# A change to a kernel

A Trainium2 kernel in Tile. Each change is traced through the code before it is run; then its result is given, and at the end why.

## The inputs

From the reference program:

~~~python
D_MODEL = 1024
BATCH = 1
SEQ = 256
DEPTH = 2
HEAD_DIM = 64
N_Q_HEADS = 8
N_KV_HEADS = 2
GQA_GROUPS = N_Q_HEADS // N_KV_HEADS
WINDOW = 128
BLOCK = 128
ATTN_WIDTH = N_Q_HEADS * HEAD_DIM
KV_WIDTH = N_KV_HEADS * HEAD_DIM
POOL_WINDOWS = (2, 4, 8, 16)
N_POOL_GROUPS = len(POOL_WINDOWS)
POOL_WIDTH = D_MODEL - ATTN_WIDTH
POOL_GROUP = POOL_WIDTH // N_POOL_GROUPS
AB_IN_WIDTH = ATTN_WIDTH + 2 * KV_WIDTH + POOL_WIDTH
AB_OUT_WIDTH = ATTN_WIDTH + POOL_WIDTH
RWKV_HEAD = 64
RWKV_HEADS = D_MODEL // RWKV_HEAD
DECAY_LORA = 64
AAA_LORA = 64
GATE_LORA = 128
N_SHIFT_MIX = 6
D_FF = 2816
N_A_LAYERS = (DEPTH + 1) // 2
N_C_LAYERS = DEPTH // 2
RMS_EPS = 1e-6
GN_EPS = 64e-5
kernel_name = "hybrid_swa_pool_rwkv7_macaron"
~~~

The reference program's inputs, by name, type and shape:

~~~text
x: float32 [1, 256, 1024]
ffn_norm: float32 [2, 2, 1024]
ffn_w_gate: float32 [2, 2, 1024, 2816]
ffn_w_up: float32 [2, 2, 1024, 2816]
ffn_w_down: float32 [2, 2, 2816, 1024]
ab_norm: float32 [1, 1024]
ab_w_in: float32 [1, 1024, 1280]
q_norm: float32 [1, 64]
k_norm: float32 [1, 64]
attn_sinks: float32 [1, 8]
pool_w: float32 [1, 4, 128, 128]
pool_scale: float32 [1, 512]
ab_w_out: float32 [1, 1024, 1024]
c_norm: float32 [1, 1024]
c_mu: float32 [1, 6, 1024]
c_w_r: float32 [1, 1024, 1024]
c_w_k: float32 [1, 1024, 1024]
c_w_v: float32 [1, 1024, 1024]
c_w0: float32 [1, 1024]
c_w1: float32 [1, 1024, 64]
c_w2: float32 [1, 64, 1024]
c_a0: float32 [1, 1024]
c_a1: float32 [1, 1024, 64]
c_a2: float32 [1, 64, 1024]
c_g1: float32 [1, 1024, 128]
c_g2: float32 [1, 128, 1024]
c_k_k: float32 [1, 1024]
c_k_a: float32 [1, 1024]
c_r_k: float32 [1, 16, 64]
c_lnx_w: float32 [1, 1024]
c_lnx_b: float32 [1, 1024]
c_w_o: float32 [1, 1024, 1024]
~~~

## The kernel

This version passes the check below.

~~~python
import math
from contextlib import ExitStack
import numpy as np
import concourse.bass as bass
import concourse.tile as tile
from concourse import mybir
F32 = mybir.dt.float32
F32R = mybir.dt.float32r
AF = mybir.ActivationFunctionType
ALU = mybir.AluOpType
AX = mybir.AxisListType
PSUM = bass.MemoryType.PSUM
D = 1024
KT = 8
FF = 2816
NG = 11
C = 64
POOL_EVERY = 100
POOL_C = 2
LAG = 1
PRE = 2
RAW = 6
RING = 3
BIG = 8
TAIL = 3
HEAD = 5
LEVELS = (16, 32)
B = 16
EM05 = math.exp(-0.5)
POOL_WINDOWS = (2, 4, 8, 16)
def shape_constants():
    f = np.float32
    out = {}
    out["ident"] = np.eye(128, dtype=f)
    slopes = 2.0 ** (-8.0 * np.arange(1, 9) / 8)
    qi = np.arange(128)[:, None]
    kj = np.arange(256)[None, :]
    dist = qi - kj + 128
    ok = (dist >= 0) & (dist < 128)
    out["alibi"] = np.stack([np.where(ok, -s * dist, -1e30) for s in slopes], 1).astype(f)
    band = np.zeros((128, 4, 2, 128), f)
    edge = np.zeros((128, 4, 16), f)
    t = np.arange(128)
    for g, w in enumerate(POOL_WINDOWS):
        d = t[None, :] - t[:, None]
        inside = (d >= 0) & (d < w)
        for h in range(2):
            count = np.minimum(t + 1 + 128 * h, w)
            band[:, g, h, :] = inside / count[None, :] - np.eye(128)
        d = t[None, :16] + 128 - t[:, None]
        edge[:, g, :] = ((d >= 0) & (d < w)) / w
    out["band"] = band
    out["edge"] = edge
    s = np.arange(128)[:, None]
    tt = np.arange(128)[None, :]
    same = (s // C) == (tt // C)
    mid = (tt // C) * C + C // 2 - 1
    tri = np.where(same & (s <= tt) & (s > mid), 1.0, 0.0) - np.where(same & (s > tt) & (s <= mid), 1.0, 0.0)
    before = np.zeros((128, 2), f)
    for c in range(2):
        before[c * C:c * C + C // 2, c] = -0.5 * EM05
    out["tri"] = np.concatenate([(0.5 * EM05 * tri).astype(f), before], 1)
    row = np.arange(128)
    si = row[:, None] % C
    ti = np.arange(C)[None, :]
    blk = (row[:, None, None] // C) == np.arange(2)[None, :, None]
    su = si < ti
    iu = si <= ti
    out["centre"] = (np.eye(128) - (row[:, None] // C == row[None, :] // C) / 64.0).astype(f)
    out["m_bd"] = (su[:, None, :] & blk).astype(f)
    out["m_si"] = np.concatenate([su, iu], 1).astype(f)
    out["m_lo"] = np.stack([(si // m % 2 == 1) & (ti // m == si // m - 1) for m in LEVELS], 1).astype(f)
    return out
def lay_out(inp):
    a = {k: np.asarray(v) for k, v in inp.items()}
    o = dict(shape_constants())
    o["x"] = a["x"].reshape(2, 128, D)
    gate = a["ffn_w_gate"].reshape(4, KT // 2, 2, 128, NG, 256)
    up = a["ffn_w_up"].reshape(4, KT // 2, 2, 128, NG, 256)
    gu = np.stack([gate, up], 0)
    o["w_gu"] = np.ascontiguousarray(gu.transpose(1, 5, 2, 4, 3, 0, 6)).reshape(4, NG, 4, 128, 1024)
    o["w_dn"] = np.ascontiguousarray(a["ffn_w_down"]).reshape(4, NG, 2, 128, 1024)
    o["gain"] = np.concatenate([a["ffn_norm"].reshape(4, D), a["ab_norm"], a["c_norm"]], 0)
    w_in = a["ab_w_in"][0]
    qp = np.stack([w_in[:, :512], w_in[:, 768:]], 0).reshape(2, 4, 2, 128, 512)
    o["w_qp"] = np.ascontiguousarray(qp.transpose(0, 1, 3, 2, 4)).reshape(2, 4, 128, 1024)
    kv = w_in[:, 512:768].reshape(2, 4, 128, 256)
    o["w_kv"] = np.ascontiguousarray(kv.transpose(0, 2, 1, 3)).reshape(2, 128, 1024)
    def by_column(w):
        w = w.reshape(-1, 4, 2, 128, 2, 512).transpose(0, 4, 1, 3, 2, 5)
        return np.ascontiguousarray(w).reshape(-1, 2, 4, 128, 1024)
    o["w_out"] = by_column(a["ab_w_out"])
    o["qk_gain"] = np.stack([np.tile(a["q_norm"][0], 2), np.tile(a["k_norm"][0], 2)], 1)
    o["sinks"] = a["attn_sinks"]
    o["pool_w"] = np.ascontiguousarray(a["pool_w"][0].transpose(1, 0, 2))
    o["pool_scale"] = np.ascontiguousarray(a["pool_scale"][0].reshape(4, 128).T)
    w3 = np.stack([a["c_w_k"][0], a["c_w_r"][0], a["c_w_v"][0], a["c_w_o"][0]], 0)
    o["w_rkvo"] = by_column(w3)
    o["mu"] = np.ascontiguousarray(a["c_mu"][0].reshape(6, 8, 128).transpose(2, 0, 1))
    l1 = np.concatenate([a["c_w1"][0], a["c_a1"][0]], 1).reshape(8, 128, 128)
    o["lora_wa"] = np.ascontiguousarray(l1.transpose(1, 0, 2)).reshape(128, 1024)
    o["lora_g"] = np.ascontiguousarray(a["c_g1"][0].reshape(8, 128, 128).transpose(1, 0, 2)).reshape(128, 1024)
    z = np.zeros((63, D), np.float32)
    o["lora_w2"] = np.concatenate([a["c_w2"][0], a["c_w0"], z], 0)
    o["lora_a2"] = np.concatenate([a["c_a2"][0], a["c_a0"], z], 0)
    o["lora_g2"] = a["c_g2"][0]
    o["chan"] = np.stack([a["c_k_k"][0], a["c_k_a"][0], a["c_r_k"][0].reshape(D), a["c_lnx_w"][0], a["c_lnx_b"][0]], 0)
    return {k: np.ascontiguousarray(v) for k, v in o.items()}
def bc(ap, axis, n):
    a = ap.unsqueeze(axis)
    shape = list(a.shape)
    shape[axis] = n
    return a.broadcast_to(shape)
class Trunk:
    def __init__(self, ctx, tc, A, out, dbg=None):
        self.tc, self.nc, self.A, self.out, self.dbg = tc, tc.nc, A, out, dbg
        self.nsplit = 0
        nc = self.nc
        P = lambda name, **k: ctx.enter_context(tc.tile_pool(name=name, **k))
        self.keep = P("keep", bufs=1)
        self.ring = P("ring", bufs=4)
        self.act = P("act", bufs=2)
        self.one = P("one", bufs=1)
        self.small = P("small", bufs=2)
        self.ps = P("ps", bufs=2, space=PSUM)
        self.dram = P("dram", bufs=2, space=bass.MemoryType.DRAM)
        self.constants()
    def mixer_pool(self, name):
        self.mix = ExitStack()
        self.mx = self.mix.enter_context(self.tc.tile_pool(name=name, bufs=1))
        self.msmall = self.mix.enter_context(self.tc.tile_pool(name=name + "s", bufs=2))
    def mixer_free(self):
        self.mix.close()
    def const(self, name, shape, src=None, eng=None, pool=None):
        t = (pool or self.keep).tile(shape, F32, name=name)
        (eng or self.nc.scalar).dma_start(out=t, in_=src if src is not None else self.A[name])
        return t
    def constants(self):
        nc, A = self.nc, self.A
        self.X = []
        for h in range(2):
            t = self.keep.tile([128, D], F32, name=f"x{h}")
            nc.sync.dma_start(out=t, in_=A["x"][h])
            self.X.append(t)
        self.ident = self.const("ident", [128, 128])
        self.mhalf = self.keep.tile([128, 8], F32, name="mhalf")
        nc.gpsimd.memset(self.mhalf, -0.5)
    def raw(self, src):
        t = self.ring.tile([128, 1024], F32, name="raw", bufs=RAW)
        self.nc.sync.dma_start(out=t, in_=src)
        return t
    def split(self, src):
        nc = self.nc
        raw = self.raw(src)
        ring, bufs = self.rings[self.nsplit % len(self.rings)]
        hi = ring.tile([128, 1024], F32R, name="whi", bufs=bufs)
        lo = ring.tile([128, 1024], F32R, name="wlo", bufs=bufs)
        nc.scalar.copy(out=hi, in_=raw)
        self.nsplit += 1
        if self.nsplit % self.pool_every == 0:
            nc.gpsimd.tensor_tensor(out=lo, in0=raw, in1=hi.bitcast(F32), op=ALU.subtract)
        else:
            nc.vector.tensor_tensor(out=lo, in0=raw, in1=hi.bitcast(F32), op=ALU.subtract)
        return hi, lo
    def mm3(self, out, xh, xl, wh, wl, start, stop):
        mm = self.nc.tensor.matmul
        mm(out, xh, wh, start=start, stop=False)
        mm(out, xh, wl, start=False, stop=False)
        mm(out, xl, wh, start=False, stop=stop)
    def rstd(self, ss, n, scale, eps, name, clamp=None):
        nc = self.nc
        r = (self.small if n == 1 else self.msmall).tile([128, n], F32, name=name)
        if clamp is None:
            nc.gpsimd.tensor_scalar(out=r, in0=ss, scalar1=scale, scalar2=eps, op0=ALU.mult, op1=ALU.add)
        else:
            nc.vector.tensor_scalar(out=r, in0=ss, scalar1=clamp, scalar2=None, op0=ALU.max)
        nc.gpsimd.tensor_tensor(out=r, in0=r, in1=self.mhalf[:, :n], op=ALU.pow)
        return r
    def norm_T(self, h, gi, consume):
        nc = self.nc
        ss = self.small.tile([128, 2], F32, name="ss")
        hn = []
        for b in range(2):
            hn.append(self.one.tile([128, 512], F32, name="hn", bufs=3))
            nc.scalar.activation(out=hn[b], in_=self.X[h][:, b * 512:(b + 1) * 512], func=AF.Square,
                                 accum_out=ss[:, b:b + 1])
        nc.gpsimd.tensor_tensor(out=ss[:, 0:1], in0=ss[:, 0:1], in1=ss[:, 1:2], op=ALU.add)
        r = self.rstd(ss[:, 0:1], 1, 1.0 / D, 1e-6, "rs")
        for b in range(2):
            s = slice(b * 512, (b + 1) * 512)
            gain = self.row(self.A["gain"][gi, s], "gain")
            nc.vector.scalar_tensor_tensor(out=hn[b], in0=self.X[h][:, s], scalar=r, in1=gain,
                                           op0=ALU.mult, op1=ALU.mult)
            ps = self.ps.tile([128, 4, 128], F32, name=f"acc{h}{b}", bufs=1)
            for i in range(4):
                nc.tensor.transpose(ps[:, i, :], hn[b][:, i * 128:(i + 1) * 128], self.ident)
            consume(b, ps)
    def xt_tiles(self, h):
        def part(n):
            t = [self.one.tile([128, 4, 128], F32R, name=f"{n}{h}{b}") for b in range(2)]
            f = lambda k: t[k // 4][:, k % 4, :]
            f.tiles = t
            return f
        return part("xh"), part("xl")
    def hilo(self, src, hi, lo):
        self.nc.scalar.copy(out=hi, in_=src)
        self.nc.vector.tensor_tensor(out=lo, in0=src, in1=hi.bitcast(F32), op=ALU.subtract)
    def norm_split(self, h, gi):
        xh, xl = self.xt_tiles(h)
        def consume(b, ps):
            self.hilo(ps, xh.tiles[b], xl.tiles[b])
        self.norm_T(h, gi, consume)
        return xh, xl
    def acc_tile(self, h):
        return [self.ps.tile([128, 512], F32, name=f"acc{h}{c}", bufs=1) for c in range(2)]
    def ffn_begin(self, st, h, f):
        st[h] = dict(f=f, x=self.norm_split(h, f), acc=None, n=0)
    def ffn_weights(self, f, g):
        A = self.A
        return ([self.split(A["w_gu"][f, g, p]) for p in range(4)],
                [self.split(A["w_dn"][f, g, p]) for p in range(2)])
    def ffn_unit(self, st, h, w):
        nc = self.nc
        wgu, wdn = w
        s_ = st[h]
        xh, xl = s_["x"]
        gu = self.ps.tile([128, 512], F32, name="gu")
        for k in range(KT):
            wh, wl = wgu[k // 2]
            s = slice(k % 2 * 512, k % 2 * 512 + 512)
            self.mm3(gu, xh(k), xl(k), wh[:, s], wl[:, s], k == 0, k == KT - 1)
        t = self.act.tile([128, 256], F32, name="t")
        nc.scalar.activation(out=t, in_=gu[:, :256], func=AF.Tanh, scale=0.5)
        nc.vector.scalar_tensor_tensor(out=t, in0=t, scalar=1.0, in1=gu[:, :256], op0=ALU.add, op1=ALU.mult)
        nc.vector.tensor_tensor(out=t, in0=t, in1=gu[:, 256:], op=ALU.mult)
        ps = self.ps.tile([128, 2, 128], F32, name="tp", bufs=1)
        for j in range(2):
            nc.tensor.transpose(ps[:, j, :], t[:, j * 128:(j + 1) * 128], self.ident)
        ah = self.act.tile([128, 2, 128], F32R, name="ah")
        al = self.act.tile([128, 2, 128], F32R, name="al")
        self.hilo(ps, ah, al)
        if s_["acc"] is None:
            s_["acc"] = self.acc_tile(h)
        n = s_["n"]
        for j in range(2):
            wh, wl = wdn[j]
            for c in range(2):
                s = slice(c * 512, (c + 1) * 512)
                self.mm3(s_["acc"][c], ah[:, j, :], al[:, j, :], wh[:, s], wl[:, s],
                         n == 0 and j == 0, n == NG - 1 and j == 1)
        s_["n"] += 1
    def ffn_end(self, st, h):
        nc = self.nc
        assert st[h]["n"] == NG
        for c in range(2):
            s = slice(c * 512, (c + 1) * 512)
            nc.vector.scalar_tensor_tensor(out=self.X[h][:, s], in0=st[h]["acc"][c], scalar=0.25,
                                           in1=self.X[h][:, s], op0=ALU.mult, op1=ALU.add)
    def add_acc(self, h, acc):
        for c in range(2):
            s = slice(c * 512, (c + 1) * 512)
            self.nc.vector.tensor_tensor(out=self.X[h][:, s], in0=acc[c], in1=self.X[h][:, s], op=ALU.add)
    def project(self, src, xs, accs, done=None):
        for c in range(2):
            for p in range(4):
                wh, wl = self.split(src[c, p])
                for (xh, xl), acc in zip(xs, accs):
                    for j in range(2):
                        k, s = 2 * p + j, slice(j * 512, (j + 1) * 512)
                        self.mm3(acc[c], xh(k), xl(k), wh[:, s], wl[:, s], k == 0, k == 7)
            if done:
                done(c)
    def ab_setup(self):
        nc, A = self.nc, self.A
        s = self.ab = {}
        self.mixer_pool("ab")
        s["kbd"] = self.mx.tile([128, 2, 2, 256], F32, name="kbd")
        nc.gpsimd.memset(s["kbd"], 0.0)
        s["qkg"] = self.const("qk_gain", [128, 2], pool=self.mx)
        s["sink"] = self.mx.tile([128, 8], F32, name="sink")
        nc.scalar.dma_start(out=s["sink"], in_=A["sinks"][0].partition_broadcast(128))
        s["ps"] = self.const("pool_scale", [128, 4], pool=self.mx)
        s["edge"] = self.const("edge", [128, 4, 16], pool=self.mx)
        s["v"] = [self.mx.tile([128, 2, 64], F32, name=f"v{h}") for h in range(2)]
        s["p"] = [self.mx.tile([128, 512], F32, name=f"p{h}") for h in range(2)]
    def ab_in(self, halves):
        nc, A = self.nc, self.A
        st = {}
        for h in halves:
            st[h] = dict(x=self.norm_split(h, 4), acc=self.acc_tile(h))
        for c in range(2):
            for p in range(4):
                wh, wl = self.split(A["w_qp"][c, p])
                for h in halves:
                    xh, xl = st[h]["x"]
                    for j in range(2):
                        k, s = 2 * p + j, slice(j * 512, (j + 1) * 512)
                        self.mm3(st[h]["acc"][c], xh(k), xl(k),
                                 wh[:, s], wl[:, s], k == 0, k == 7)
        for h in halves:
            st[h]["kv"] = self.ps.tile([128, 256], F32, name="gu")
        for p in range(2):
            wh, wl = self.split(A["w_kv"][p])
            for h in halves:
                xh, xl = st[h]["x"]
                for j in range(4):
                    k, s = 4 * p + j, slice(j * 256, (j + 1) * 256)
                    self.mm3(st[h]["kv"], xh(k), xl(k), wh[:, s], wl[:, s], k == 0, k == 7)
        return st
    def ab_mix(self, h, st):
        nc, A, ab = self.nc, self.A, self.ab
        acc, kv = st["acc"], st["kv"]
        one, small = self.mx, self.msmall
        v, pz, kbd = ab["v"][h], ab["p"][h], ab["kbd"]
        bank = self.banks(("ms", f"acc{h}0"))
        tk = small.tile([128, 128], F32, name="tk", bufs=1)
        nc.scalar.activation(out=tk, in_=kv[:, :128], func=AF.Square)
        sk = small.tile([128, 2], F32, name="sk")
        nc.vector.tensor_reduce(out=sk, in_=tk.rearrange("p (a b) -> p a b", a=2), axis=AX.X, op=ALU.add)
        rk = self.rstd(sk, 2, 1.0 / 64, 1e-6, "rk")
        kd = one.tile([128, 2, 2, 64], F32, name="kd")
        nc.vector.tensor_tensor(out=kd, in0=bc(kv[:, :128].rearrange("p (a b) -> p a b", a=2), 2, 2),
                                in1=bc(bc(rk, 2, 2), 3, 64), op=ALU.mult)
        nc.scalar.copy(out=v, in_=kv[:, 128:].rearrange("p (a b) -> p a b", a=2))
        kps = bank([128, 2, 128])
        for a in range(2):
            nc.tensor.transpose(kps[:, a, :], kd[:, a].rearrange("p a b -> p (a b)"), self.ident)
        for b in range(2):
            r = slice(64 * b, 64 * b + 64)
            nc.scalar.activation(out=kbd[r, :, b, 128 * h:128 * h + 128], in_=kps[r], func=AF.Copy,
                                 scale=ab["qkg"][r, 1:2])
        tq = one.tile([128, 512], F32, name="tq")
        nc.scalar.activation(out=tq, in_=acc[0], func=AF.Square)
        sq = small.tile([128, 8], F32, name="sq")
        nc.vector.tensor_reduce(out=sq, in_=tq.rearrange("p (a b) -> p a b", a=8), axis=AX.X, op=ALU.add)
        rq = self.rstd(sq, 8, 1.0 / 64, 1e-6, "rq")
        nc.vector.tensor_tensor(out=tq.rearrange("p (a b) -> p a b", a=8),
                                in0=acc[0].rearrange("p (a b) -> p a b", a=8), in1=bc(rq, 2, 64), op=ALU.mult)
        qps = bank([128, 4, 128])
        for i in range(4):
            nc.tensor.transpose(qps[:, i, :], tq[:, i * 128:(i + 1) * 128], self.ident)
        qT = one.tile([128, 4, 128], F32, name="qT")
        nc.scalar.activation(out=qT, in_=qps, func=AF.Copy, scale=ab["qkg"][:, 0:1])
        nc.scalar.copy(out=pz, in_=acc[1])
        k0 = 0 if h else 128
        nk = 256 - k0
        s = one.tile([128, 8, nk], F32, name="s")
        mx = small.tile([128, 8], F32, name="mx")
        for i in range(4):
            bias = one.tile([128, 2, nk], F32, name="bias", bufs=2)
            nc.scalar.dma_start(out=bias, in_=A["alibi"][:, 2 * i:2 * i + 2, k0:])
            sps = bank([128, 2, nk])
            nc.tensor.matmul(sps, qT[:, i, :], kbd[:, i // 2, :, 0:nk], start=True, stop=True)
            nc.vector.scalar_tensor_tensor(out=s[:, 2 * i:2 * i + 2, :], in0=sps, scalar=0.125, in1=bias,
                                           op0=ALU.mult, op1=ALU.add)
            nc.vector.tensor_reduce(out=mx[:, 2 * i:2 * i + 2], in_=s[:, 2 * i:2 * i + 2, :], axis=AX.X, op=ALU.max)
        nc.vector.tensor_tensor(out=mx, in0=mx, in1=ab["sink"], op=ALU.max)
        nm = small.tile([128, 8], F32, name="nm")
        nc.vector.tensor_scalar(out=nm, in0=mx, scalar1=-1.0, scalar2=None, op0=ALU.mult)
        es = small.tile([128, 8], F32, name="es")
        nc.vector.tensor_tensor(out=es, in0=ab["sink"], in1=mx, op=ALU.subtract)
        nc.scalar.activation(out=es, in_=es, func=AF.Exp)
        den = small.tile([128, 8], F32, name="den")
        for i in range(8):
            nc.scalar.activation(out=s[:, i, :], in_=s[:, i, :], func=AF.Exp, bias=nm[:, i:i + 1],
                                 accum_out=den[:, i:i + 1])
        nc.vector.tensor_tensor(out=den, in0=den, in1=es, op=ALU.add)
        rden = small.tile([128, 8], F32, name="rden")
        nc.vector.reciprocal(out=rden, in_=den)
        nb = nk // 128
        pT = one.tile([128, nb, 8, 128], F32, name="pT")
        for b in range(nb):
            for q in range(2):
                tp = bank([128, 4, 128])
                for i in range(4):
                    nc.tensor.transpose(tp[:, i, :], s[:, 4 * q + i, b * 128:(b + 1) * 128], self.ident)
                if q:
                    nc.scalar.copy(out=pT[:, b, 4 * q:4 * q + 4, :], in_=tp)
                else:
                    nc.vector.tensor_copy(out=pT[:, b, 4 * q:4 * q + 4, :], in_=tp)
        ops = bank([128, 8, 64])
        for i in range(8):
            for b in range(nb):
                vv = ab["v"][h - nb + 1 + b]
                nc.tensor.matmul(ops[:, i, :], pT[:, b, i, :], vv[:, i // 4, :], start=b == 0, stop=b == nb - 1)
        o = one.tile([128, 512], F32, name="tq")
        nc.vector.tensor_tensor(out=o.rearrange("p (a b) -> p a b", a=8), in0=ops, in1=bc(rden, 2, 64), op=ALU.mult)
        mh, ml = self.xt_tiles(h)
        tp = bank([128, 4, 128])
        for i in range(4):
            nc.tensor.transpose(tp[:, i, :], o[:, i * 128:(i + 1) * 128], self.ident)
        self.hilo(tp, mh.tiles[0], ml.tiles[0])
        band = one.tile([128, 4, 128], F32, name="band")
        nc.scalar.dma_start(out=band, in_=A["band"][:, :, h, :])
        pw = one.tile([128, 4, 128], F32, name="pw")
        nc.scalar.dma_start(out=pw, in_=A["pool_w"])
        pp = bank([128, 4, 128])
        for g in range(4):
            cs = slice(g * 128, (g + 1) * 128)
            nc.tensor.matmul(pp[:, g, :], pz[:, cs], band[:, g, :], start=True, stop=h == 0)
            if h:
                nc.tensor.matmul(pp[:, g, 0:16], ab["p"][0][:, cs], ab["edge"][:, g, :], start=False, stop=True)
        mp = one.tile([128, 4, 128], F32, name="mp")
        nc.scalar.copy(out=mp, in_=pp)
        po = bank([128, 4, 128])
        for g in range(4):
            nc.tensor.matmul(po[:, g, :], pw[:, g, :], mp[:, g, :], start=True, stop=True)
        nc.vector.tensor_tensor(out=mp, in0=po, in1=bc(ab["ps"], 2, 128), op=ALU.mult)
        self.hilo(mp, mh.tiles[1], ml.tiles[1])
        return mh, ml
    def ab_out(self, halves, xs):
        accs = [self.acc_tile(h) for h in halves]
        self.project(self.A["w_out"][0], xs, accs)
        for h, acc in zip(halves, accs):
            self.add_acc(h, acc)
    def c_setup(self):
        nc, A = self.nc, self.A
        s = self.cs = {}
        self.mixer_pool("c")
        s["mu"] = self.const("mu", [128, 6, 8], pool=self.mx)
        for n, shp in (("tri", [128, 130]), ("m_bd", [128, 2, 64]), ("centre", [128, 128]), ("m_si", [128, 128]), ("m_lo", [128, 2, 64])):
            s[n] = self.const(n, shp, pool=self.mx)
        s["hprev"] = self.mx.tile([128, 8], F32, name="hprev")
        nc.gpsimd.memset(s["hprev"], 0.0)
        for n in ("bd0", "bd1"):
            s[n] = self.mx.tile([128, 8, 2, 128], F32, name=n)
            nc.gpsimd.memset(s[n], 0.0)
        for n in ("ubd", "sbd"):
            s[n] = [self.mx.tile([128, 2, 128], F32, name=f"{n}{i}") for i in range(2)]
            for t in s[n]:
                nc.gpsimd.memset(t, 0.0)
        s["S"] = self.mx.tile([128, 8, 64], F32, name="S")
        s["XL"] = self.mx.tile([128, B, B], F32, name="XL")
        nc.gpsimd.memset(s["XL"], 0.0)
        nc.gpsimd.memset(s["XL"].rearrange("p a b -> p (a b)")[:, ::B + 1], 1.0)
        for n in ("lw", "la"):
            s[n] = self.mx.tile([128, 128], F32, name=n)
            nc.gpsimd.memset(s[n], 0.0)
            nc.gpsimd.memset(s[n][64:65, :], 1.0)
    def c_in(self, h):
        nc, A, cs, one = self.nc, self.A, self.cs, self.mx
        st = {}
        hT = one.tile([128, 8, 129], F32, name="hT")
        nc.gpsimd.tensor_copy(out=hT[:, :, 0:1], in_=cs["hprev"].unsqueeze(2))
        def consume(b, ps):
            nc.scalar.copy(out=hT[:, 4 * b:4 * b + 4, 1:129], in_=ps)
        self.norm_T(h, 5, consume)
        nc.gpsimd.tensor_copy(out=cs["hprev"].unsqueeze(2), in_=hT[:, :, 128:129])
        xx = one.tile([128, 8, 128], F32, name="xx")
        nc.vector.tensor_tensor(out=xx, in0=hT[:, :, 0:128], in1=hT[:, :, 1:129], op=ALU.subtract)
        def lerp(i, b):
            xi = self.one.tile([128, 512], F32, name="hn", bufs=3).rearrange("p (a b) -> p a b", a=4)
            for k in range(4):
                nc.vector.scalar_tensor_tensor(out=xi[:, k, :], in0=xx[:, 4 * b + k, :],
                                               scalar=cs["mu"][:, i, 4 * b + k:4 * b + k + 1],
                                               in1=hT[:, 4 * b + k, 1:129], op0=ALU.mult, op1=ALU.add)
            return xi
        def lora1(l1, i, cols):
            ps = self.ps.tile([128, 128], F32, name=f"acc{h}0", bufs=1)
            for b in range(2):
                xi = lerp(i, b)
                for k in range(4):
                    nc.tensor.matmul(ps[:cols.stop - cols.start], l1[:, 4 * b + k, cols], xi[:, k, :],
                                     start=b == 0 and k == 0, stop=b == 1 and k == 3)
            return ps
        l1 = self.raw(A["lora_wa"]).rearrange("p (k c) -> p k c", k=8)
        for n, i, col, func in (("lw", 1, 0, AF.Tanh), ("la", 4, 64, AF.Copy)):
            ps = lora1(l1, i, slice(col, col + 64))
            nc.scalar.activation(out=cs[n][:64], in_=ps[:64], func=func)
        for j, (n, i) in enumerate((("k", 2), ("r", 0), ("v", 3))):
            xh, xl = self.xt_tiles(h)
            for b in range(2):
                self.hilo(lerp(i, b), xh.tiles[b], xl.tiles[b])
            acc = self.acc_tile(h)
            t = st[n] = one.tile([128, D], F32, name="c_" + n)
            self.project(A["w_rkvo"][j], [(xh, xl)], [acc],
                         lambda c: nc.scalar.activation(out=t[:, c * 512:(c + 1) * 512], in_=acc[c], func=AF.Copy,
                                                        scale=-1.0 if n == "v" else 1.0))
        g1 = self.raw(A["lora_g"]).rearrange("p (k c) -> p k c", k=8)
        ps = lora1(g1, 5, slice(0, 128))
        sg = one.tile([128, 128], F32, name="sg")
        nc.scalar.activation(out=sg, in_=ps, func=AF.Tanh, scale=0.5)
        nc.vector.tensor_scalar(out=sg, in0=sg, scalar1=0.5, scalar2=0.5, op0=ALU.mult, op1=ALU.add)
        st["sg"] = sg
        return st
    def lora2(self, n, G):
        t = self.mx.tile([128, 512], F32, name="l2", bufs=2)
        self.nc.sync.dma_start(out=t, in_=self.A[n][:, G * 512:(G + 1) * 512])
        return t
    def row(self, src, name="row"):
        t = self.one.tile([128, 512], F32, name=name, bufs=2 if name == "row" else 1)
        self.nc.scalar.dma_start(out=t, in_=src.partition_broadcast(128))
        return t
    def chan(self, i, G):
        return self.row(self.A["chan"][i, G * 512:(G + 1) * 512])
    def banks(self, names):
        turn = [0]
        def bank(shape):
            turn[0] += 1
            n = names[turn[0] % len(names)]
            return self.ps.tile(shape, F32, name=n, bufs=1)
        return bank
    def pool_mult(self, out, a, b):
        self.nc.gpsimd.tensor_tensor(out=out, in0=a, in1=b, op=ALU.mult)
    def tmp(self):
        return self.mx.tile([128, 512], F32, name="tmp", bufs=4)
    def turn(self, bank, src, n=4):
        ps = bank([128, n, 128])
        for i in range(n):
            self.nc.tensor.transpose(ps[:, i, :], src[:, i, :], self.ident)
        return ps
    def c_core(self, h, st):
        one = self.mx
        bank = st["bank"] = self.banks(("ms", f"acc{h}0", f"acc{h}1"))
        for n, shp in (("AR", [128, 8, 2, 128]), ("KK", [128, 8, 2, 192]), ("BB", [128, 8, 2, 128])):
            st[n] = one.tile(shp, F32, name=n)
        st["abt"] = one.tile([128, 8, 2, 2, 64], F32, name="abt")
        st["Pe"] = self.msmall.tile([128, 8, 2, 2], F32, name="Pe", bufs=2)
        for G in range(2):
            self.c_prep(h, G, st)
            self.c_gram(h, G, st)
        nc, cs = self.nc, self.cs
        v5 = st["v"].rearrange("p (a b c) -> p a b c", a=8, b=2)
        for c in range(2):
            for b in range(2):
                rs = slice(64 * b, 64 * b + 64)
                nc.scalar.dma_start(out=cs["bd1"][rs, :, c, rs], in_=v5[64 * c:64 * c + 64, :, b, :])
        for G in range(2):
            col = slice(G * 512, (G + 1) * 512)
            nc.gpsimd.tensor_tensor(out=st["v"][:, col].rearrange("p (a b) -> p a b", a=8),
                                    in0=st["v"][:, col].rearrange("p (a b) -> p a b", a=8),
                                    in1=bc(st[f"bs{G}"], 2, 64), op=ALU.mult)
        self.c_inverse(h, st)
        st["yT"] = one.tile([128, 8, 2, 64], F32, name="abt")
        for c in range(2):
            for q in range(4):
                self.c_chunk(h, c, q, st)
        for G in range(2):
            self.c_post(h, G, st)
    def c_prep(self, h, G, st):
        nc, A, cs, one, small, tmp, bank = self.nc, self.A, self.cs, self.mx, self.msmall, self.tmp, st["bank"]
        T = nc.vector.tensor_tensor
        col = slice(G * 512, (G + 1) * 512)
        h8 = lambda t: t.rearrange("p (a b) -> p a b", a=8)
        g4 = lambda t: t.rearrange("p (a b) -> p a b", a=4)
        r, k = (st[n][:, col] for n in "rk")
        zw = bank([128, 512])
        nc.tensor.matmul(zw, cs["lw"], self.lora2("lora_w2", G), start=True, stop=True)
        lw = tmp()
        nc.scalar.activation(out=lw, in_=zw, func=AF.Tanh, scale=0.5)
        nc.scalar.activation(out=lw, in_=lw, func=AF.Copy, bias=1.0)
        za = bank([128, 512])
        nc.tensor.matmul(za, cs["la"], self.lora2("lora_a2", G), start=True, stop=True)
        ta = tmp()
        nc.scalar.activation(out=ta, in_=za, func=AF.Tanh, scale=0.5)
        Pt = one.tile([128, 4, 2, 65], F32, name="Pt")
        Pi = one.tile([128, 4, 128], F32, name="Pi")
        Pe = st["Pe"][:, 4 * G:4 * G + 4]
        for e in range(2):
            a = slice(2 * e, 2 * e + 2)
            cps = bank([128, 2, 130])
            for i in range(2):
                nc.tensor.matmul(cps[:, i, :], lw[:, (2 * e + i) * 128:(2 * e + i + 1) * 128], cs["tri"],
                                 start=True, stop=True)
            cv = cps[:, :, :128].rearrange("p a (c t) -> p a c t", c=2)
            nc.scalar.activation(out=Pt[:, a, :, 1:65], in_=cv, func=AF.Exp, scale=-1.0)
            nc.scalar.activation(out=Pt[:, a, :, 0], in_=cps[:, :, 128:130], func=AF.Exp, scale=-1.0)
            nc.scalar.activation(out=Pi[:, a], in_=cps[:, :, :128], func=AF.Exp)
            nc.scalar.activation(out=Pe[:, a, :, 0], in_=cps[:, :, 128:130], func=AF.Exp)
        nc.gpsimd.tensor_copy(out=Pe[:, :, :, 1], in_=Pt[:, :, :, 64])
        kk = tmp()
        self.pool_mult(kk, k, self.chan(0, G))
        sq = tmp()
        nc.scalar.activation(out=sq, in_=kk, func=AF.Square)
        ssk = small.tile([128, 8], F32, name="ssk")
        nc.vector.tensor_reduce(out=ssk, in_=h8(sq), axis=AX.X, op=ALU.add)
        rsk = self.rstd(ssk, 8, None, None, "rsk", clamp=1e-24)
        nc.vector.tensor_scalar(out=rsk, in0=rsk, scalar1=-1.0, scalar2=None, op0=ALU.mult)
        T(out=h8(kk), in0=h8(kk), in1=bc(rsk, 2, 64), op=ALU.mult)
        pk = lambda ps: ps.rearrange("p a (c t) -> p a c t", c=2)
        AR = st["AR"][:, 4 * G:4 * G + 4]
        pkk = self.turn(bank, g4(kk))
        T(out=AR[:, :, :, 0:64], in0=pk(pkk), in1=Pt[:, :, :, 0:64], op=ALU.mult)
        pr = self.turn(bank, g4(r))
        T(out=AR[:, :, :, 64:128], in0=pk(pr), in1=Pt[:, :, :, 1:65], op=ALU.mult)
        nc.scalar.activation(out=ta, in_=ta, func=AF.Copy, scale=-0.5, bias=-0.5)
        b = tmp()
        self.pool_mult(b, kk, ta)
        nc.vector.scalar_tensor_tensor(out=ta, in0=ta, scalar=1.0, in1=self.chan(1, G), op0=ALU.add, op1=ALU.mult)
        nc.vector.scalar_tensor_tensor(out=ta, in0=ta, scalar=-1.0, in1=k, op0=ALU.add, op1=ALU.mult)
        for src, dst in ((b, "bd0"), (ta, "bd1")):
            ps = self.turn(bank, g4(src))
            for rs in (slice(0, 64), slice(64, 128)):
                T(out=cs[dst][rs, 4 * G:4 * G + 4, :, rs], in0=pk(ps)[rs], in1=pk(Pi)[rs], op=ALU.mult)
        sq = tmp()
        self.pool_mult(sq, r, self.chan(2, G))
        self.pool_mult(sq, sq, ta)
        bs = st[f"bs{G}"] = small.tile([128, 8], F32, name=f"bs{G}", bufs=1)
        nc.vector.tensor_reduce(out=bs, in_=h8(sq), axis=AX.X, op=ALU.add)
    def c_gram(self, h, G, st):
        nc, cs, bank = self.nc, self.cs, st["bank"]
        T = nc.vector.tensor_tensor
        g = slice(4 * G, 4 * G + 4)
        AR, KK, BB, abt = st["AR"], st["KK"], st["BB"], st["abt"]
        for c in range(2):
            gp = bank([128, 4, 128])
            for i in range(4):
                nc.tensor.matmul(gp[:, i, :], cs["bd0"][:, 4 * G + i, c, :], AR[:, 4 * G + i, c, :],
                                 start=True, stop=True)
            T(out=abt[:, g, c], in0=bc(gp[:, :, 0:64], 2, 2), in1=bc(cs["m_bd"], 1, 4), op=ALU.mult)
            T(out=BB[:, g, c, 0:64], in0=gp[:, :, 64:128], in1=bc(cs["m_si"][:, 64:128], 1, 4), op=ALU.mult)
            gp = bank([128, 4, 128])
            for i in range(4):
                nc.tensor.matmul(gp[:, i, :], cs["bd1"][:, 4 * G + i, c, :], AR[:, 4 * G + i, c, :],
                                 start=True, stop=True)
            T(out=KK[:, g, c, 0:128], in0=gp, in1=bc(cs["m_si"], 1, 4), op=ALU.mult)
            if h == 1 and c == 1:
                continue
            for n, dst, o in (("bd0", BB, 64), ("bd1", KK, 128)):
                ps = self.turn(bank, cs[n][:, g, c])
                for rs in (slice(0, 64), slice(64, 128)):
                    nc.scalar.copy(out=dst[rs, g, c, o:o + 64], in_=ps[rs, :, rs])
    def c_inverse(self, h, st):
        nc, cs, one, bank = self.nc, self.cs, self.mx, st["bank"]
        T = nc.vector.tensor_tensor
        abt, XL, xtbd = st["abt"], cs["XL"], cs["bd0"]
        n = C // B
        ds = self.dram.tile([2 * n, 16, B, B], F32, name="ds")
        a5 = abt.rearrange("p a c b t -> p (a c) b t")
        for i in range(2 * n):
            b, k = divmod(i, n)
            (nc.sync, nc.scalar)[i % 2].dma_start(out=ds[i].rearrange("g s t -> s g t"),
                                                  in_=a5[B * i:B * i + B, :, b, B * k:B * k + B])
        L = self.tmp()[:, :B * B].rearrange("p (a b) -> p a b", a=B)
        nc.sync.dma_start(out=L, in_=ds.rearrange("i g s t -> (i g) s t"))
        H = B // 2
        L4, X4 = (t.rearrange("p (d a) b -> p d a b", d=2) for t in (L, XL))
        for t in range(1, H):
            pr = self.tmp().rearrange("p (a b c) -> p a b c", a=H, b=H)
            for d in range(2):
                o = d * H
                T(out=pr[:, d, :t, :t], in0=bc(L[:, o:o + t, o + t], 1, t),
                  in1=XL[:, o:o + t, o:o + t].rearrange("p s i -> p i s"), op=ALU.mult)
            for d in range(2):
                o = d * H
                nc.vector.tensor_reduce(out=XL[:, o + t, o:o + t], in_=pr[:, d, :t, :t], axis=AX.X, op=ALU.add)
        pr = self.tmp().rearrange("p (a b c) -> p a b c", a=H, b=H)
        Z = one.tile([128, H, H], F32, name="Z")
        T(out=pr, in0=bc(L[:, 0:H, H:].rearrange("p s t -> p t s"), 2, H),
          in1=bc(XL[:, 0:H, 0:H].rearrange("p s i -> p i s"), 1, H), op=ALU.mult)
        nc.vector.tensor_reduce(out=Z, in_=pr, axis=AX.X, op=ALU.add)
        pr = self.tmp().rearrange("p (a b c) -> p a b c", a=H, b=H)
        T(out=pr, in0=bc(XL[:, H:, H:], 2, H), in1=bc(Z.rearrange("p u i -> p i u"), 1, H), op=ALU.mult)
        nc.vector.tensor_reduce(out=XL[:, H:, 0:H], in_=pr, axis=AX.X, op=ALU.add)
        dx = self.dram.tile([2 * n, 16, B, B], F32, name="dx")
        nc.sync.dma_start(out=dx.rearrange("i g t s -> (i g) t s"), in_=XL)
        X = one.tile([128, 8, 2, 2, 64], F32, name="X")
        nc.gpsimd.memset(X, 0.0)
        x5 = X.rearrange("p a c d s -> p (a c) d s")
        for i in range(2 * n):
            k = i % n
            (nc.sync, nc.scalar)[i % 2].dma_start(out=x5[B * i:B * i + B, :, 0, B * k:B * k + B],
                                                  in_=dx[i].rearrange("g t s -> t g s"))
        def turned(G, c):
            tp = bank([128, 4, 128])
            for i in range(4):
                nc.tensor.transpose(tp[:, i, :], X[:, 4 * G + i, c].rearrange("p a t -> p (a t)"), self.ident)
            for rs in (slice(0, 64), slice(64, 128)):
                nc.scalar.copy(out=xtbd[rs, 4 * G:4 * G + 4, c, rs], in_=tp[rs, :, rs])
        units = [(G, c) for c in range(2) for G in range(2)]
        for G, c in units:
            g = slice(4 * G, 4 * G + 4)
            nc.scalar.copy(out=X[:, g, c, 1, :], in_=X[:, g, c, 0, :])
            turned(G, c)
        for l in range(len(LEVELS)):
            for G, c in units:
                g = slice(4 * G, 4 * G + 4)
                gp = bank([128, 4, 64])
                for i in range(4):
                    nc.tensor.matmul(gp[:, i, :], abt[:, 4 * G + i, c].rearrange("p a t -> p (a t)"),
                                     X[:, 4 * G + i, c, 0, :], start=True, stop=True)
                gst = one.tile([128, 4, 64], F32, name="gst", bufs=2)
                T(out=gst, in0=gp, in1=bc(cs["m_lo"][:, l], 1, 4), op=ALU.mult)
                xp = bank([128, 4, 64])
                for i in range(4):
                    nc.tensor.matmul(xp[:, i, :], xtbd[:, 4 * G + i, c, :], gst[:, i, :], start=True, stop=True)
                T(out=X[:, g, c], in0=bc(xp, 2, 2), in1=X[:, g, c], op=ALU.add)
                turned(G, c)
    def c_chunk(self, h, c, q, st):
        nc, cs, one, small, bank = self.nc, self.cs, self.mx, self.msmall, st["bank"]
        T = nc.vector.tensor_tensor
        mm = nc.tensor.matmul
        first, last = h == 0 and c == 0, h == 1 and c == 1
        halves = (slice(0, 64), slice(64, 128))
        p2 = slice(2 * q, 2 * q + 2)
        AR, KK, BB, Pe, S = st["AR"], st["KK"], st["BB"], st["Pe"], cs["S"]
        ubd, sbd = cs["ubd"][q % 2], cs["sbd"][q % 2]
        if not first:
            fac = small.tile([128, 2], F32, name="fac")
            carry = Pe[:, p2, 0, 1] if c else cs["carry"][:, p2, 1, 1]
            nc.gpsimd.tensor_tensor(out=fac, in0=carry, in1=Pe[:, p2, c, 0], op=ALU.mult)
            for rs in halves:
                T(out=sbd[rs, :, rs], in0=S[rs, p2], in1=bc(fac[rs], 2, 64), op=ALU.mult)
        nk = 128 if last else 192
        wys = bank([128, 2, nk])
        for i in range(2):
            mm(wys[:, i, :], cs["bd1"][:, 2 * q + i, c, :], KK[:, 2 * q + i, c, :nk], start=True, stop=first)
            if not first:
                mm(wys[:, i, :128], sbd[:, i, :], AR[:, 2 * q + i, c, :], start=False, stop=True)
        wd = one.tile([128, 2, 2, 64], F32, name="dup", bufs=3)
        nc.scalar.copy(out=wd, in_=bc(wys[:, :, 0:64], 2, 2))
        ys = one.tile([128, 2, nk - 64], F32, name="ys", bufs=2)
        nc.scalar.copy(out=ys, in_=wys[:, :, 64:])
        tp = self.turn(bank, wd.rearrange("p a b t -> p a (b t)"), 2)
        W = one.tile([128, 2, 64], F32, name="W", bufs=2)
        for rs in halves:
            nc.scalar.copy(out=W[rs], in_=tp[rs, :, rs])
        up = bank([128, 2, 64])
        for i in range(2):
            mm(up[:, i, :], cs["bd0"][:, 2 * q + i, c, :], W[:, i, :], start=True, stop=True)
        nc.vector.tensor_copy(out=ubd[halves[0], :, halves[0]], in_=up[halves[0]])
        nc.scalar.copy(out=ubd[halves[1], :, halves[1]], in_=up[halves[1]])
        yp = bank([128, 2, nk - 64])
        for i in range(2):
            mm(yp[:, i, :], ubd[:, i, :], BB[:, 2 * q + i, c, :nk - 64], start=True, stop=True)
        if not last:
            sd = one.tile([128, 2, 2, 64], F32, name="dup", bufs=3)
            T(out=sd, in0=bc(yp[:, :, 64:128], 2, 2), in1=bc(ys[:, :, 64:128], 2, 2), op=ALU.add)
            tp = self.turn(bank, sd.rearrange("p a b t -> p a (b t)"), 2)
            for rs in halves:
                if first:
                    nc.vector.tensor_copy(out=S[rs, p2], in_=tp[rs, :, rs])
                else:
                    T(out=S[rs, p2], in0=tp[rs, :, rs], in1=sbd[rs, :, rs], op=ALU.add)
        T(out=st["yT"][:, p2, c, :], in0=yp[:, :, 0:64], in1=ys[:, :, 0:64], op=ALU.add)
        if c == 1:
            cs["carry"] = Pe
    def c_post(self, h, G, st):
        nc, one, small, tmp, bank = self.nc, self.mx, self.msmall, self.tmp, st["bank"]
        T = nc.vector.tensor_tensor
        col = slice(G * 512, (G + 1) * 512)
        h8 = lambda t: t.rearrange("p (a b) -> p a b", a=8)
        yp = bank([128, 4, 128])
        for i in range(4):
            nc.tensor.matmul(yp[:, i, :], st["yT"][:, 4 * G + i].rearrange("p c t -> p (c t)"), self.cs["centre"],
                             start=True, stop=True)
        yf = yp.rearrange("p a b -> p (a b)")
        sq = tmp()
        nc.scalar.activation(out=sq, in_=yf, func=AF.Square)
        y = tmp()
        T(out=y, in0=yf, in1=self.chan(3, G), op=ALU.mult)
        var = small.tile([128, 8], F32, name="var")
        nc.vector.tensor_reduce(out=var, in_=h8(sq), axis=AX.X, op=ALU.add)
        rv = self.rstd(var, 8, 1.0 / 64, 64e-5, "rv")
        bon = st["v"][:, col]
        nc.gpsimd.tensor_tensor(out=bon, in0=bon, in1=self.chan(4, G), op=ALU.add)
        T(out=h8(y), in0=h8(y), in1=bc(rv, 2, 64), op=ALU.mult)
        T(out=y, in0=y, in1=bon, op=ALU.add)
        gp = bank([128, 512])
        nc.tensor.matmul(gp, st["sg"], self.lora2("lora_g2", G), start=True, stop=True)
        T(out=y, in0=gp, in1=y, op=ALU.mult)
        if "y" not in st:
            st["y"] = self.xt_tiles(h)
        yh, yl = st["y"]
        ps = self.turn(bank, y.rearrange("p (a b) -> p a b", a=4))
        self.hilo(ps, yh.tiles[G], yl.tiles[G])
    def c_out(self, h, st):
        acc = self.acc_tile(h)
        self.project(self.A["w_rkvo"][3], [st["y"]], [acc])
        self.add_acc(h, acc)
    def store(self, h):
        self.nc.sync.dma_start(out=self.out[h], in_=self.X[h])
def trunk(tc, A, out, stop=None):
    with ExitStack() as ctx:
        t = Trunk(ctx, tc, A, out)
        run = stop if stop is not None else list(range(6))
        ab, c = 1 in run, 4 in run
        def big_ring():
            t.big = tc.tile_pool(name="ra", bufs=BIG)
            p = t.big.__enter__()
            t.rings = [(t.ring, RING), (p, BIG), (p, BIG)]
            t.pool_every = POOL_EVERY
        def small_ring():
            t.big.__exit__(None, None, None)
            t.rings = [(t.ring, RING)]
            t.pool_every = POOL_C
        def together(f, st, groups, finish0=True, finish1=True):
            w, n = {}, len(groups)
            for i in range(n + LAG):
                if i < n:
                    w[i] = t.ffn_weights(f, groups[i])
                    t.ffn_unit(st, 0, w[i])
                if i == n - 1 and finish0:
                    t.ffn_end(st, 0)
                if i >= LAG:
                    t.ffn_unit(st, 1, w.pop(i - LAG))
            if finish1:
                t.ffn_end(st, 1)
        def alone(f, st, h, groups):
            for g in groups:
                t.ffn_unit(st, h, t.ffn_weights(f, g))
        def ffn(f):
            st = {}
            for h in range(2):
                t.ffn_begin(st, h, f)
            together(f, st, list(range(NG)))
        every = list(range(NG))
        big_ring()
        if 0 in run:
            ffn(0)
        if ab:
            t.ab_setup()
            st = t.ab_in((0, 1))
            xs = [t.ab_mix(h, st[h]) for h in range(2)]
            t.ab_out((0, 1), xs)
            t.mixer_free()
        if 2 in run:
            ffn(1)
        if not c:
            for f in (2, 3):
                if f + (f > 0) + (f > 2) in run:
                    ffn(f)
        else:
            s2 = {}
            if 3 in run:
                for h in range(2):
                    t.ffn_begin(s2, h, 2)
                together(2, s2, every[:NG - TAIL], False, False)
                alone(2, s2, 0, every[NG - TAIL:])
                t.ffn_end(s2, 0)
            small_ring()
            t.c_setup()
            if 3 in run:
                alone(2, s2, 1, every[NG - TAIL:NG - TAIL + PRE])
            c0 = t.c_in(0)
            t.c_core(0, c0)
            if 3 in run:
                alone(2, s2, 1, every[NG - TAIL + PRE:])
                t.ffn_end(s2, 1)
            c1 = t.c_in(1)
            t.c_out(0, c0)
            s3 = {}
            if 5 in run:
                t.ffn_begin(s3, 0, 3)
            t.c_core(1, c1)
            if 5 in run:
                alone(3, s3, 0, every[:HEAD])
            t.c_out(1, c1)
            t.mixer_free()
            big_ring()
            if 5 in run:
                t.ffn_begin(s3, 1, 3)
                together(3, s3, every[HEAD:], True, False)
                t.store(0)
                alone(3, s3, 1, every[:HEAD])
                t.ffn_end(s3, 1)
        for h in range(2):
            if not (c and 5 in run and h == 0):
                t.store(h)
        t.big.__exit__(None, None, None)
def kernel(**inputs):
    import concourse.bacc as bacc
    from concourse.bass_utils import run_bass_kernel_spmd
    nc = bacc.Bacc("TRN2", target_bir_lowering=False, num_devices=1)
    arrays = lay_out(inputs)
    A = {k: nc.dram_tensor(k, a.shape, mybir.dt.from_np(a.dtype), kind="ExternalInput").ap()
         for k, a in arrays.items()}
    out = nc.dram_tensor("out", (2, 128, D), F32, kind="ExternalOutput").ap()
    with tile.TileContext(nc) as tc:
        trunk(tc, A, out)
    r = run_bass_kernel_spmd(nc, [arrays], core_ids=[0])
    return np.asarray(r.results[0]["out"]).reshape(1, 256, D)
~~~

## The check

Each version is built for the chip and then run in the instruction-level simulator with its race detector on. The run must end, and the outputs must be finite and agree with the reference within bounds. A version can fail by a data race, a semaphore race, a deadlock, NaN or inf, wrong values, a read of memory that it has not written, or a refusal by the build. The simulator fills memory that was never written with NaN and refuses most reads of bytes that still belong to an earlier tile. Tile gives a tile its slot at its first write; tiles of one tag take their slots in the order in which the code first writes them, while other ready work may be reordered; a deadlock over slots is found when the kernel is built.

## Change 1, to the kernel above

~~~diff
--- before.py
+++ after.py
@@ -24,6 +24,7 @@
 BIG = 8
 TAIL = 3
 HEAD = 5
+HB = 1
 LEVELS = (16, 32)
 B = 16
 EM05 = math.exp(-0.5)
@@ -773,8 +774,6 @@
 def trunk(tc, A, out, stop=None):
     with ExitStack() as ctx:
         t = Trunk(ctx, tc, A, out)
-        run = stop if stop is not None else list(range(6))
-        ab, c = 1 in run, 4 in run
         def big_ring():
             t.big = tc.tile_pool(name="ra", bufs=BIG)
             p = t.big.__enter__()
@@ -784,79 +783,80 @@
             t.big.__exit__(None, None, None)
             t.rings = [(t.ring, RING)]
             t.pool_every = POOL_C
-        def together(f, st, groups, finish0=True, finish1=True):
+        def together(f, st, groups, hook=None):
             w, n = {}, len(groups)
             for i in range(n + LAG):
                 if i < n:
                     w[i] = t.ffn_weights(f, groups[i])
                     t.ffn_unit(st, 0, w[i])
-                if i == n - 1 and finish0:
-                    t.ffn_end(st, 0)
+                if i == n - 1:
+                    yield
                 if i >= LAG:
                     t.ffn_unit(st, 1, w.pop(i - LAG))
-            if finish1:
-                t.ffn_end(st, 1)
+                if i == 5 and hook:
+                    hook()
         def alone(f, st, h, groups):
             for g in groups:
                 t.ffn_unit(st, h, t.ffn_weights(f, g))
-        def ffn(f):
-            st = {}
-            for h in range(2):
-                t.ffn_begin(st, h, f)
-            together(f, st, list(range(NG)))
         every = list(range(NG))
+        S = [{}, {}, {}, {}]
         big_ring()
-        if 0 in run:
-            ffn(0)
-        if ab:
-            t.ab_setup()
-            st = t.ab_in((0, 1))
-            xs = [t.ab_mix(h, st[h]) for h in range(2)]
-            t.ab_out((0, 1), xs)
-            t.mixer_free()
-        if 2 in run:
-            ffn(1)
-        if not c:
-            for f in (2, 3):
-                if f + (f > 0) + (f > 2) in run:
-                    ffn(f)
-        else:
-            s2 = {}
-            if 3 in run:
-                for h in range(2):
-                    t.ffn_begin(s2, h, 2)
-                together(2, s2, every[:NG - TAIL], False, False)
-                alone(2, s2, 0, every[NG - TAIL:])
-                t.ffn_end(s2, 0)
-            small_ring()
-            t.c_setup()
-            if 3 in run:
-                alone(2, s2, 1, every[NG - TAIL:NG - TAIL + PRE])
-            c0 = t.c_in(0)
-            t.c_core(0, c0)
-            if 3 in run:
-                alone(2, s2, 1, every[NG - TAIL + PRE:])
-                t.ffn_end(s2, 1)
-            c1 = t.c_in(1)
-            t.c_out(0, c0)
-            s3 = {}
-            if 5 in run:
-                t.ffn_begin(s3, 0, 3)
-            t.c_core(1, c1)
-            if 5 in run:
-                alone(3, s3, 0, every[:HEAD])
-            t.c_out(1, c1)
-            t.mixer_free()
-            big_ring()
-            if 5 in run:
-                t.ffn_begin(s3, 1, 3)
-                together(3, s3, every[HEAD:], True, False)
-                t.store(0)
-                alone(3, s3, 1, every[:HEAD])
-                t.ffn_end(s3, 1)
         for h in range(2):
-            if not (c and 5 in run and h == 0):
-                t.store(h)
+            t.ffn_begin(S[0], h, 0)
+        rest = together(0, S[0], every, t.ab_setup)
+        next(rest)
+        t.ffn_end(S[0], 0)
+        a0 = t.ab_in((0,))
+        list(rest)
+        t.ffn_end(S[0], 1)
+        m0 = t.ab_mix(0, a0[0])
+        a1 = t.ab_in((1,))
+        t.ab_out((0,), [m0])
+        t.ffn_begin(S[1], 0, 1)
+        m1 = t.ab_mix(1, a1[1])
+        alone(1, S[1], 0, every[:HB])
+        t.ab_out((1,), [m1])
+        t.mixer_free()
+        t.ffn_begin(S[1], 1, 1)
+        rest = together(1, S[1], every[HB:])
+        next(rest)
+        t.ffn_end(S[1], 0)
+        t.ffn_begin(S[2], 0, 2)
+        list(rest)
+        for g in every[:HB]:
+            alone(1, S[1], 1, [g])
+            if g == HB - 1:
+                t.ffn_end(S[1], 1)
+                t.ffn_begin(S[2], 1, 2)
+            alone(2, S[2], 0, [g])
+        list(together(2, S[2], every[HB:NG - TAIL]))
+        alone(2, S[2], 0, every[NG - TAIL:])
+        t.ffn_end(S[2], 0)
+        left = every[NG - TAIL:] + every[:HB]
+        small_ring()
+        t.c_setup()
+        alone(2, S[2], 1, left[:PRE])
+        c0 = t.c_in(0)
+        t.c_core(0, c0)
+        alone(2, S[2], 1, left[PRE:])
+        t.ffn_end(S[2], 1)
+        c1 = t.c_in(1)
+        t.c_out(0, c0)
+        t.ffn_begin(S[3], 0, 3)
+        t.c_core(1, c1)
+        alone(3, S[3], 0, every[:HEAD])
+        t.c_out(1, c1)
+        t.mixer_free()
+        big_ring()
+        t.ffn_begin(S[3], 1, 3)
+        rest = together(3, S[3], every[HEAD:])
+        next(rest)
+        t.ffn_end(S[3], 0)
+        list(rest)
+        t.store(0)
+        alone(3, S[3], 1, every[:HEAD])
+        t.ffn_end(S[3], 1)
+        t.store(1)
         t.big.__exit__(None, None, None)
 def kernel(**inputs):
     import concourse.bacc as bacc
~~~

### Trace

1. Hunks, in order.
 - `HB = 1` is added: a Python constant for the group index split.
 - `run`, `ab` and `c` are dropped, so every phase is always built.
 - `together` becomes a generator: the `ffn_end` calls leave it, `yield` stands at `i == n - 1` between half 0's unit and half 1's unit, and `hook()` runs at `i == 5`. Tags touched include `whi`/`wlo` (pool `ring` 3 slots, pool `ra` 8), `gu` (2 PSUM banks), `tp`, `acc1c`.
 - The body now interleaves: `ab_in((0,))` between `next(rest)` and `list(rest)`; `ab_in((1,))` before `ab_out((0,), [m0])`; feed-forward layers 1 and 2 overlap by half, with group 0 of half 1 moved last.
 - `store(0)` moves after `list(rest)`, and `store(1)` is explicit.

2. Generator mechanics. `together(0, S[0], every, t.ab_setup)` has n = 11, LAG = 1, so i runs 0..11. At i = 5 the hook calls `ab_setup`, before the yield, so `t.ab` exists for `ab_mix`. At i = 10, `w[10]` is built, unit 0 of group 10 is traced, then the generator yields. Not yet traced at that moment: `t.ffn_unit(st, 1, w.pop(i - LAG))` for group 9 (rest of i = 10) and for group 10 (i = 11). Two groups of weights are still owed a reader.

3. What comes between. After `next(rest)`, `t.ffn_end(S[0], 0)` asserts n == 11 for half 0: units 0..10 are traced, so it holds. Then `a0 = t.ab_in((0,))` traces `norm_split(0, 4)`, eight `split(A["w_qp"][c, p])`, then `st[h]["kv"] = self.ps.tile([128, 256], F32, name="gu")`, two `split(A["w_kv"][p])`, and the matmuls into `kv`. Only then does `list(rest)` trace half 1's units 9 and 10. Each of those opens with `gu = self.ps.tile([128, 512], F32, name="gu")`.

4. Question: do the ten new splits find slots? Number the splits from 0. Six per group gives 66 splits, 0..65, in layer 0. Group 9 owns 54..59, group 10 owns 60..65, and `ab_in` owns 66..75. With `self.rings[self.nsplit % len(self.rings)]` and rings `[(ring, 3), (ra, 8), (ra, 8)]`, indices divisible by 3 go to `ring` and the others to `ra`.
 - `ring`: the last three tiles before 66 are 57, 60 and 63. All belong to groups 9 and 10.
 - `ra`: the last eight before 67 are 55, 56, 58, 59, 61, 62, 64 and 65. All belong to groups 9 and 10.
 So all eleven slots of each of `whi` and `wlo` hold tiles that half 1's units 9 and 10 still have to read. Split 66 needs 57 released, and split 67 needs 55.

5. Question: can half 1's unit 9 run ahead and release them? Its x tiles `xh1*`, `xl1*` are live and its weights are loaded, so its operands are ready, and other ready work may be reordered. Its first instruction, however, is a matmul that is the first write of a `gu` tile. In code order the `gu` tiles are: unit 0 of group 10, then `kv` of `ab_in((0,))`, then unit 1 of group 9. Tiles of one tag are first written in code order, so unit 9 of half 1 cannot write its `gu` before `kv` gets its first write.

6. When is `kv` first written? By `self.mm3(st[h]["kv"], xh(k), xl(k), wh[:, s], wl[:, s], k == 0, k == 7)` with p = 0, which needs split 74. 74 % 3 = 2, so it lives in `ra`, and in its tags it follows 67, 68, 70, 71 and 73. The first of these, 67, already needs a slot held by group 9 or 10. The loop closes:
 - `kv` first write waits for split 74, which waits for split 67 in `ra`;
 - split 67 waits for release of 55;
 - 55 is read by half 1's unit 9 (gate/up piece p = 1), whose matmul writes its `gu`;
 - that `gu` waits for `kv`'s first write.
 The second `gu` bank does not help: the block is the order of first writes, not the bank count.

7. Can some other slot break the cycle? No other `ra` tile is live: 8 slots, 8 tiles, all from groups 9 and 10. The down-weight tiles 58, 59, 64 and 65 are read later still in the same units. `raw` has 6 slots and here only feeds the splits. The w_qp matmuls never start either, since split 66 in `ring` is stuck on 57. The Trainium skill does not state the order of first writes within a tag; the order rule stated with the check decides this.

8. Was this cycle present before? There `ab_in` was traced after the whole of `ffn(0)`, so the last `gu` of half 1 preceded `kv` and the weights drained first. The cycle comes from moving ten splits plus a `gu` tile ahead of the two pending units.

9. The other `next(rest)` points. For layer 1, `t.ffn_begin(S[2], 0, 2)` sits between: it touches `gain`, `hn`, `ss`, `rs`, `acc00`, `acc01`, `xh0*` and `xl0*`, with neither a split nor `gu`. Half 0's last readers were already traced, and `ffn_end` released its accumulators. No cycle. For layer 3 only `ffn_end` stands between.

10. Accumulation counts. Layer 1: half 0 takes 1 + 10, half 1 takes 10 + 1, both 11. Layer 2: half 0 takes 1 + 7 + 3 = 11; half 1 takes 7 in `together`, then `left` = [8, 9, 10, 0] as 2 + 2, total 11. Layer 3: half 0 takes 5 + 6, half 1 takes 6 + 5. The start flag follows `n == 0` and the stop flag `n == NG - 1`, so group order is immaterial. The asserts hold.

11. The attention interleave. `ab_mix(0)` first asks for bank `acc00` (turn 1 picks `names[1]`) while `acc[0]` is still to be read. Those reads (`tq` square and multiply) do not depend on `kps`, so the slot can be freed. `ab_in((1,))` uses `acc10`, `acc11` and a `gu`, disjoint from `ab_out((0,), ...)` on `acc00`, `acc01`. `ab["v"][0]` and `kbd` columns 0..127 are written in `ab_mix(0)` before `ab_mix(1)` reads them. Pools close in nesting order: `ab` closes before `ra`.

12. Weighing. Step 6's cycle holds on every schedule, since it uses only slot counts and first-write order within tags, and it would be found when the kernel is built, before any value exists. No other fault was found. The forecast is a deadlock over `gu` and the `whi`/`wlo` slots at the first `ab_in((0,))`. What doubt remains is whether the builder really holds `gu` to code order.

Verdict before the run: it deadlocks (chance of passing: 12 in 100).

### Result

The version deadlocked.

~~~text
DeadlockException: Deadlock detected!
Tile bias_1845 (needed by I-1846, InstDMACopy from kernel.py::352) is waiting for a slot of tag 'bias' (without tag= or offset=, a tile's tag is its name) of pool 'ab' (bufs=2); all of that tag's slots are held by bias_1833, bias_1839.
Tile gain_1557 (needed by I-1558, InstDMACopy from kernel.py::493) is waiting for a slot of tag 'gain' (without tag= or offset=, a tile's tag is its name) of pool 'one' (bufs=1); all of that tag's slots are held by gain_1547.
Tile band_2360 (needed by I-2361, InstDMACopy from kernel.py::395) is waiting for a slot of tag 'band' (without tag= or offset=, a tile's tag is its name) of pool 'ab' (bufs=1); all of that tag's slots are held by band_1910.
Tile pw_2362 (needed by I-2363, InstDMACopy from kernel.py::397) is waiting for a slot of tag 'pw' (without tag= or offset=, a tile's tag is its name) of pool 'ab' (bufs=1); all of that tag's slots are held by pw_1912.
Tile row_6094 (needed by I-6095, InstDMACopy from kernel.py::493) is waiting for a slot of tag 'row' (without tag= or offset=, a tile's tag is its name) of pool 'one' (bufs=2); all of that tag's slots are held by row_6048, row_6075.
Tile whi_1468 (needed by I-1470, InstTensorCopy from kernel.py::159) is waiting for a slot of tag 'whi' (without tag= or offset=, a tile's tag is its name) of pool 'ring' (bufs=3); all of that tag's slots are held by whi_1318, whi_1336, whi_1450.
Tile whi_1583 (needed by I-1585, InstTensorCopy from kernel.py::159) is waiting for a slot of tag 'whi' (without tag= or offset=, a tile's tag is its name) of pool 'ra' (bufs=8); all of that tag's slots are held by whi_1324, whi_1330, whi_1342, whi_1348, whi_1456, whi_1462, whi_1474, whi_1480.
Tile raw_1629 (needed by I-1630, InstDMACopy from kernel.py::151) is waiting for a slot of tag 'raw' (without tag= or offset=, a tile's tag is its name) of pool 'ring' (bufs=6); all of that tag's slots are held by raw_1466, raw_1569, raw_1581, raw_1593, raw_1605, raw_1617.
[cut]
~~~

## Trying a fix

Step 6 found this cycle. The cut message shows it earlier: `whi_1468`, likely split 63, finds `ring` held by `whi_1318`, `whi_1336`, `whi_1450`, two of them likely group 9's. `kv` must leave the `gu` order; tag `ms`, idle then, keeps `ab_in((0,))` where it stands.

~~~diff
--- before.py
+++ after.py
@@ -300,5 +300,5 @@
                                  wh[:, s], wl[:, s], k == 0, k == 7)
         for h in halves:
-            st[h]["kv"] = self.ps.tile([128, 256], F32, name="gu")
+            st[h]["kv"] = self.ps.tile([128, 256], F32, name="ms", bufs=1)
         for p in range(2):
             wh, wl = self.split(A["w_kv"][p])
~~~

Half 1's units 9 and 10 now follow only feed-forward tiles in `gu`, so they can release their weights to splits 63 and 66 to 75. PSUM stays at eight banks: `gu` 2, `tp` 1, `acc` 4, `ms` 1. `ab_mix` takes `ms` for `qps` after the reads of `kv`, and `ab_in((1,))` waits for an `ab_mix(0)` that needs no split. A later fault hidden by this one is the main risk. Chance of passing: 84 in 100.

The patched version passed the check.

The run confirms that `kv` outside the `gu` order lets the build finish and the check pass, though not on a chip. The patch cures the fault. In the forecast, "66 to 75" is wrong at 75: it takes split 66's slot, which `ab_in((0,))` itself frees. The price is that `kv` of `ab_in((1,))` waits for `ab_mix(0)` to leave `ms`. Tracing `ab_in((0,))` after `list(rest)` is another place, not run.

## Why change 1 failed

The rule comes from the check's description: tiles of one tag are first written in code order. A tile whose first write needs a weight slot must therefore not stand in its tag ahead of the tiles that other units must write before they can free that slot. In the first kernel `ab_in` came after the whole of `ffn(0)`, so every `gu` tile of layer 0 preceded `kv`.

On a chip. The build stops while the instructions are being ordered, so no program exists and nothing reaches a chip.

The trace in hindsight. Step 6 decided it, and its cycle through the `gu` order holds: the patched version changes only the tag of `kv`, and it passes. The printed part of the message has no line on `gu`; that link rests on the code and on the patched run.

Step 4 lists the last `ring` tiles in code order, "57, 60 and 63", but they are not the holders at the stop: those are 54, 57 and 60, with 63 itself waiting.

Step 7's "split 66 in `ring` is stuck on 57" is therefore only part of it: 66 first queues behind 63, which waits for a slot of 54, 57 or 60. So half 0's unit for group 10 could not finish either, nor could `ffn_end(S[0], 0)`, whose `X[0]` feeds the operands of `kv`: a second closed path through the same `gu` order, which the trace passed over.

The doubt left in step 12, whether the builder holds `gu` to code order, is settled in effect: taking `kv` out of that order was enough.

Apart from the deadlock, step 1 is false in "`store(0)` moves after `list(rest)`": before the change, too, it stood after the whole of `together`, half 1's units included.

To carry over. When a generator or split loop defers units that still read rotating weight slots, list the tiles then held per tag. Check whether a tile traced before the resume takes an earlier place in a tag the deferred units must write, while its own first write waits, directly or through its operands, for a slot that only those units can free.
